# A change to a kernel

A Trainium2 kernel in Tile. Each change is traced through the code before it is run; then its result is given, and at the end why.

## The reference

~~~python
import math
import jax, jax.numpy as jnp
from jax import lax
import numpy as np
D_MODEL = 1024
BATCH = 1
SEQ = 1024
DEPTH = 1
HEAD_DIM = 64
DIL_GROUPS = ((128, 1), (512, 4), (2048, 16))
N_GROUPS = 3
HEADS_PER_GROUP = 4
N_ATTN_HEADS = N_GROUPS * HEADS_PER_GROUP
ATTN_W = N_ATTN_HEADS * HEAD_DIM
ATTN_OUT_W = HEADS_PER_GROUP * HEAD_DIM
BLK = 128
SGU_CHUNK = 128
SGU_GROUPS = 4
SGU_W = 512
SGU_GROUP_W = SGU_W // SGU_GROUPS
N_BRANCH = 2
IN_W = 3 * ATTN_W + 2 * SGU_W + N_BRANCH * D_MODEL
MEM_LEN = 256
MEM_HEADS = 4
MEM_HEAD_DIM = 128
MEM_W = MEM_HEADS * MEM_HEAD_DIM
D_FF = -(-8 * D_MODEL // (3 * 256)) * 256
EPS = 1e-6
kernel_name = "hybrid_dilated_attn_sgu_gated_block"
def rmsnorm(x, g):
    xf = x.astype(jnp.float32)
    r = lax.rsqrt(jnp.mean(xf * xf, axis=-1, keepdims=True) + EPS)
    return (xf * r * g.astype(jnp.float32)).astype(x.dtype)
def alibi_slopes_grouped():
    def pow2(n):
        start = 2.0 ** (-8.0 / n)
        return [start ** (i + 1) for i in range(n)]
    n = N_ATTN_HEADS
    if math.log2(n).is_integer():
        s = pow2(n)
    else:
        c = 2 ** int(math.floor(math.log2(n)))
        s = pow2(c) + pow2(2 * c)[0::2][: n - c]
    s = np.array(sorted(s, reverse=True), dtype=np.float32)
    return s.reshape(N_GROUPS, HEADS_PER_GROUP)
def dilated_causal_window_attention(q, k, v, slopes, window, dilation):
    B, S, H, Dh = q.shape
    n_back = window // dilation
    assert n_back <= BLK
    sub_len = -(-S // dilation)
    L = -(-sub_len // BLK) * BLK
    S_pad = L * dilation
    nb = L // BLK
    def to_blocks(t):
        t = jnp.pad(t, ((0, 0), (0, S_pad - S), (0, 0), (0, 0)))
        t = t.reshape(B, nb, BLK, dilation, H, Dh)
        return t.transpose(0, 3, 4, 1, 2, 5)
    def with_prev(t):
        prev = jnp.pad(t, ((0, 0), (0, 0), (0, 0), (1, 0), (0, 0), (0, 0)))[:, :, :, :-1]
        return jnp.concatenate([prev, t], axis=4)
    qb = to_blocks(q)
    kk = with_prev(to_blocks(k))
    vv = with_prev(to_blocks(v))
    s = jnp.einsum('brhnqd,brhnkd->brhnqk', qb, kk).astype(jnp.float32) * (Dh ** -0.5)
    steps = (np.arange(BLK)[:, None] + BLK) - np.arange(2 * BLK)[None, :]
    band = (steps >= 0) & (steps <= n_back)
    no_prev = (np.arange(nb)[:, None, None] == 0) & (np.arange(2 * BLK)[None, None, :] < BLK)
    valid = band[None] & ~no_prev
    dist = jnp.asarray((np.clip(steps, 0, None) * dilation).astype(np.float32))
    bias = -jnp.asarray(slopes)[:, None, None, None] * dist[None, None]
    s = jnp.where(jnp.asarray(valid), s + bias, -jnp.inf)
    mx = jnp.max(s, axis=-1, keepdims=True)
    e = jnp.exp(s - mx)
    den = jnp.sum(e, axis=-1, keepdims=True)
    o = jnp.einsum('brhnqk,brhnkd->brhnqd', e, vv.astype(jnp.float32)) / den
    lse = (mx + jnp.log(den))[..., 0]
    o = o.transpose(0, 3, 4, 1, 2, 5).reshape(B, S_pad, H, Dh)[:, :S]
    lse = lse.transpose(0, 3, 4, 1, 2).reshape(B, S_pad, H)[:, :S]
    return o, lse
def spatial_gating(uv, w_s, b_s, g):
    B, S, _ = uv.shape
    z = jax.nn.gelu(uv)
    u, v = jnp.split(z, 2, axis=-1)
    v = rmsnorm(v, g)
    v = v.reshape(B, S // SGU_CHUNK, SGU_CHUNK, SGU_GROUPS, SGU_GROUP_W)
    mixed = jnp.einsum('gts,bnsgc->bntgc', jnp.tril(w_s), v) + b_s.T[:, :, None]
    return u * mixed.reshape(B, S, SGU_W)
def memory_cross_attention(c, m, w_q, w_kv, w_o):
    B, S, _ = c.shape
    M = m.shape[1]
    q = (c @ w_q).reshape(B, S, MEM_HEADS, MEM_HEAD_DIM)
    kv = (m @ w_kv).reshape(B, M, 2, MEM_HEADS, MEM_HEAD_DIM)
    k, v = kv[:, :, 0], kv[:, :, 1]
    s = jnp.einsum('bshd,bmhd->bhsm', q, k).astype(jnp.float32) * (MEM_HEAD_DIM ** -0.5)
    p = jax.nn.softmax(s, axis=-1)
    o = jnp.einsum('bhsm,bmhd->bshd', p, v.astype(jnp.float32)).astype(c.dtype)
    return o.reshape(B, S, MEM_W) @ w_o
def setup_inputs(seed: int = 0) -> dict:
    key = jax.random.key(seed)
    ks = jax.random.split(key, 24)
    f32 = jnp.float32
    def nrm(k, shape, scale):
        return jax.random.normal(k, shape, f32) * scale
    def gain(k, shape):
        return 1.0 + 0.02 * jax.random.normal(k, shape, f32)
    L = DEPTH
    return {
        "x": nrm(ks[0], (BATCH, SEQ, D_MODEL), 1.0),
        "mem": nrm(ks[1], (BATCH, MEM_LEN, D_MODEL), 1.0),
        "g_mix": gain(ks[2], (L, D_MODEL)),
        "w_in": nrm(ks[3], (L, D_MODEL, IN_W), D_MODEL ** -0.5),
        "b_gate": nrm(ks[4], (L, N_BRANCH * D_MODEL), 0.1),
        "w_sgu_spatial": nrm(ks[5], (L, SGU_GROUPS, SGU_CHUNK, SGU_CHUNK), 0.5 * SGU_CHUNK ** -0.5),
        "b_sgu_spatial": 1.0 + nrm(ks[6], (L, SGU_GROUPS, SGU_CHUNK), 0.1),
        "g_sgu": gain(ks[7], (L, SGU_W)),
        "w_branch_attn": nrm(ks[8], (L, ATTN_OUT_W, D_MODEL), ATTN_OUT_W ** -0.5),
        "w_branch_sgu": nrm(ks[9], (L, SGU_W, D_MODEL), SGU_W ** -0.5),
        "w_out": nrm(ks[10], (L, D_MODEL, D_MODEL), D_MODEL ** -0.5),
        "g_cross": gain(ks[11], (L, D_MODEL)),
        "g_mem": gain(ks[12], (L, D_MODEL)),
        "w_q_cross": nrm(ks[13], (L, D_MODEL, MEM_W), D_MODEL ** -0.5),
        "w_kv_cross": nrm(ks[14], (L, D_MODEL, 2 * MEM_W), D_MODEL ** -0.5),
        "w_o_cross": nrm(ks[15], (L, MEM_W, D_MODEL), MEM_W ** -0.5),
        "g_ffn": gain(ks[16], (L, D_MODEL)),
        "w_gate_up": nrm(ks[17], (L, D_MODEL, 2 * D_FF), D_MODEL ** -0.5),
        "w_down": nrm(ks[18], (L, D_FF, D_MODEL), D_FF ** -0.5),
        "g_final": gain(ks[19], (D_MODEL,)),
    }
def reference(x, mem, g_mix, w_in, b_gate, w_sgu_spatial, b_sgu_spatial, g_sgu,
              w_branch_attn, w_branch_sgu, w_out, g_cross, g_mem, w_q_cross,
              w_kv_cross, w_o_cross, g_ffn, w_gate_up, w_down, g_final):
    B, S, D = x.shape
    slopes = alibi_slopes_grouped()
    h = x
    for l in range(DEPTH):
        a = rmsnorm(h, g_mix[l])
        proj = a @ w_in[l]
        q, k, v, uv, gl = jnp.split(
            proj, [ATTN_W, 2 * ATTN_W, 3 * ATTN_W, 3 * ATTN_W + 2 * SGU_W], axis=-1)
        q = q.reshape(B, S, N_GROUPS, HEADS_PER_GROUP, HEAD_DIM)
        k = k.reshape(B, S, N_GROUPS, HEADS_PER_GROUP, HEAD_DIM)
        v = v.reshape(B, S, N_GROUPS, HEADS_PER_GROUP, HEAD_DIM)
        outs, lses = [], []
        for gi, (win, dil) in enumerate(DIL_GROUPS):
            o, lse = dilated_causal_window_attention(
                q[:, :, gi], k[:, :, gi], v[:, :, gi], slopes[gi], win, dil)
            outs.append(o)
            lses.append(lse)
        outs = jnp.stack(outs)
        alpha = jax.nn.softmax(jnp.stack(lses), axis=0)
        y_attn = jnp.sum(alpha[..., None] * outs, axis=0).reshape(B, S, ATTN_OUT_W).astype(x.dtype)
        y_sgu = spatial_gating(uv, w_sgu_spatial[l], b_sgu_spatial[l], g_sgu[l])
        gates = jax.nn.sigmoid((gl + b_gate[l]).astype(jnp.float32)).astype(x.dtype)
        gates = gates.reshape(B, S, N_BRANCH, D)
        merged = (gates[:, :, 0] * (y_attn @ w_branch_attn[l])
                  + gates[:, :, 1] * (y_sgu @ w_branch_sgu[l]))
        h = h + merged @ w_out[l]
        c = rmsnorm(h, g_cross[l])
        m = rmsnorm(mem, g_mem[l])
        h = h + memory_cross_attention(c, m, w_q_cross[l], w_kv_cross[l], w_o_cross[l])
        f = rmsnorm(h, g_ffn[l])
        gt, up = jnp.split(f @ w_gate_up[l], 2, axis=-1)
        h = h + (jax.nn.silu(gt) * up) @ w_down[l]
    return rmsnorm(h, g_final)
_drawn_inputs = setup_inputs
def setup_inputs(seed=0):
    import zlib
    import numpy as np
    out = dict(_drawn_inputs(seed))
    spreads = {}
    factors = {'g_mix': 5.16,
     'b_gate': 3.449,
     'g_sgu': 8.0,
     'g_cross': 8.0,
     'g_mem': 8.0,
     'g_ffn': 11.137,
     'g_final': 8.031}
    for name, (base, spread) in spreads.items():
        noise = np.random.default_rng([zlib.crc32(name.encode()), seed]).standard_normal(out[name].shape)
        drawn = base * np.exp(spread * noise) if base else spread * noise
        out[name] = __import__('jax').numpy.asarray(drawn.astype(out[name].dtype))
    for name, factor in factors.items():
        out[name] = (out[name] * factor).astype(out[name].dtype)
    return out
~~~

## The kernel

This version passes the check below. Parts that the changes do not touch are left out, as marked.

~~~python
from contextlib import ExitStack
import concourse.bass as bass
import concourse.tile as tile
from concourse import mybir
from concourse.masks import make_identity
from concourse._compat import with_exitstack
F32 = mybir.dt.float32
F32R = mybir.dt.float32r
I32 = mybir.dt.int32
AF = mybir.ActivationFunctionType
ALU = mybir.AluOpType
PSUM = bass.MemoryType.PSUM
P = 128
D = 1024
S = 1024
NK = D // P
NT = S // P
HALF = 512
HD = 64
GROUPS = 3
HPG = 4
ATTN_W = 768
SGU_W = 512
MEM = 256
MH = 4
MEM_W = 512
FF = 2816
NJ = FF // P
EPS = 1e-6
MASKED = 1e30
class Order:
    def __init__(self, limit):
        self.now = 0.0
        self.limit = limit
        self.live = []
        self.waiting = []
    def spawn(self, gen, delay=0.0, key=None):
        self.waiting.append([self.now + delay, gen, key])
    def _advance(self, th):
        try:
            cost, lat = next(th[1])
            self.now += cost
            th[0] = self.now + lat
        except StopIteration:
            self.live.remove(th)
    def _chains(self):
        while True:
            while self.waiting and len(self.live) < self.limit:
                self.live.append(self.waiting.pop(0))
            for th in self.live:
                if th[0] <= self.now:
                    self._advance(th)
                    break
            else:
                return
    def run(self, main):
        for cost, _ in main:
            self.now += cost
            self._chains()
        self.join()
    def busy(self, key=None):
        return any(key is None or th[2] == key for th in self.live + self.waiting)
    def join(self, key=None):
        while self.busy(key):
            self._chains()
            if self.live:
                self.now = max(self.now, min(th[0] for th in self.live))
# ... lines 68 to 93 left out
):
    nc = tc.nc
    const = ctx.enter_context(tc.tile_pool(name="const", bufs=1))
    small = ctx.enter_context(tc.tile_pool(name="small", bufs=2))
    big = ctx.enter_context(tc.tile_pool(name="big", bufs=8))
    heap = ctx.enter_context(tc.tile_pool(name="heap", bufs=20))
    wst = ctx.enter_context(tc.tile_pool(name="wst", bufs=3))
    whl = ctx.enter_context(tc.tile_pool(name="whl", bufs=4))
    wk = ctx.enter_context(tc.tile_pool(name="wk", bufs=8))
    pp = ctx.enter_context(tc.tile_pool(name="pp", bufs=8, space=PSUM))
    dram = ctx.enter_context(tc.tile_pool(name="dram", bufs=1, space=bass.MemoryType.DRAM))
    def H(name, dt=F32, shape=(P, 1024)):
        return heap.tile(list(shape), dt, name=name, tag="h")
    def BIG(name, shape):
        return big.tile(list(shape), F32R, name=name, tag="b")
    def W(name, dt=F32, shape=(P, 512)):
        return wk.tile(list(shape), dt, name=name, tag="w")
    def PS(name="ps", shape=(P, 512)):
        return pp.tile(list(shape), F32, name=name, tag="p")
    def split(src, hi, lo, pin=False, eng=None):
        i = nc.scalar.activation(hi, src, AF.Copy)
        if pin:
            tc.keep_in_program_order(i)
        (eng or nc.vector).tensor_sub(lo, src, hi.bitcast(F32))
    def load(srcs):
        st = wst.tile([P, 1024], F32, name="wst", tag="st")
        n = 0
        for s in srcs:
            _, k, c = s.shape
            nc.sync.dma_start(st[:, n:n + k * c].rearrange("p (k c) -> p k c", c=c), s)
            n += k * c
        return st, n
    def load_split(srcs, shape, dst=None, eng=None):
        ld = load(srcs)
        yield
        st, n = ld
        if dst is None:
            wh = whl.tile([P, 1024], F32R, name="wh", tag="hi")
            wl = whl.tile([P, 1024], F32R, name="wl", tag="lo")
            dst = (wh, wl)
        split(st[:, :n], dst[0][:, :n], dst[1][:, :n], eng=eng)
        k, c = shape
        yield tuple(d[:, :n].rearrange("p (k c) -> p k c", c=c) for d in dst)
    def cols(w, c0, n, k0=0, k1=NK):
        return w[0, k0 * P:k1 * P, c0:c0 + n].rearrange("(k p) c -> p k c", p=P)
    def mm3(ps, terms, t):
        n = len(terms)
        for i, (lh, ll, rh, rl) in enumerate(terms):
            nc.tensor.matmul(ps, lhsT=lh, rhs=rh, start=(i == 0), stop=False)
            nc.tensor.matmul(ps, lhsT=lh, rhs=rl, start=False, stop=False)
            nc.tensor.matmul(ps, lhsT=ll, rhs=rh, start=False, stop=(i == n - 1))
            yield 3 * t, 0.0
    ident = const.tile([P, P], F32, name="ident")
    make_identity(nc, ident)
    def rsqrt(ss, n, count):
        t = [small.tile([P, 8], F32, name=f"rt{i}", tag=f"rt{i}")[:, :n] for i in range(3)]
        ms, y, q = t
        yi = small.tile([P, 8], I32, name="ryi", tag="ryi")[:, :n]
        nc.vector.tensor_scalar(ms, ss, 1.0 / count, EPS, op0=ALU.mult, op1=ALU.add)
        nc.vector.tensor_scalar(yi, ms.bitcast(I32), 1, None, op0=ALU.logical_shift_right)
        nc.vector.tensor_scalar(y.bitcast(I32), yi, -1, 0x5F3759DF, op0=ALU.mult, op1=ALU.add)
        for _ in range(3):
            nc.vector.tensor_mul(q, y, y)
            nc.vector.scalar_tensor_tensor(q, q, -0.5, ms, op0=ALU.mult, op1=ALU.mult)
            nc.vector.scalar_tensor_tensor(y, q, 1.5, y, op0=ALU.add, op1=ALU.mult)
        return y
    def neg_rsqrt(ss, n):
        ms = [small.tile([P, 2], F32, name=f"nm{i}", tag=f"nm{i}") for i in range(3)]
        yi = small.tile([P, 2], I32, name="nyi", tag="nyi")
        y = small.tile([P, 2], F32, name="ny", tag="ny", bufs=4)
        q = small.tile([P, 2], F32, name="nq", tag="nq")
# ... lines 165 to 177 left out
    def norm_rows(srcs, hn=None, pin=False):
        n = len(srcs)
        ss = small.tile([P, 8], F32, name="ss", tag="ss")
        hn = hn or [H("hn") for _ in srcs]
        for i, s in enumerate(srcs):
            a = nc.scalar.activation(hn[i], s, AF.Square, accum_out=ss[:, i:i + 1])
            if pin:
                tc.keep_in_program_order(a)
        r = neg_rsqrt(ss[:, :n], n)
        for i, s in enumerate(srcs):
            nc.vector.tensor_scalar(hn[i], s, r[:, i:i + 1], None, op0=ALU.mult)
        return hn
    def turn(hn, g, dst):
        for kk in range(4):
            ps = PS("psT")
            for k2 in range(2):
                for i in range(2):
                    k = 2 * kk + k2
                    nc.tensor.transpose(ps[:, k2 * 256 + i * P:k2 * 256 + (i + 1) * P],
                                        hn[i][:, k * P:(k + 1) * P], ident)
            hi, lo = dst(kk)
            for k2 in range(2):
                gc = colc[:, g + 2 * kk + k2:g + 2 * kk + k2 + 1]
                p = ps[:, k2 * 256:(k2 + 1) * 256]
                nc.scalar.activation(hi[:, k2], p, AF.Copy, scale=gc)
                nc.vector.scalar_tensor_tensor(lo[:, k2], p, gc, hi[:, k2].bitcast(F32),
                                               op0=ALU.mult, op1=ALU.subtract)
            yield 0.44, 0.3
    def norm_T(srcs, g, dst, lat=5.0, hn=None, pin=False):
        hn = norm_rows(srcs, hn, pin)
        yield 0.0, lat
        yield from turn(hn, g, dst)
    G_MIX, G_CROSS, G_MEM, G_FFN = 20, 28, 36, 44
    order = Order(4)
    T512, T256, T128 = 0.2135, 0.107, 0.107
    plan = []
    def plan_w(*items):
        plan.extend(items)
    ready_w = []
    def start_w():
        g = plan.pop(0)()
        next(g)
        return g
    def next_w(ahead=2):
        while plan and len(ready_w) < 1 + ahead:
            ready_w.append(next(start_w()))
        return ready_w.pop(0)
    def chunk(w, c0, eng=None):
        return lambda: load_split([cols(w, c0, P)], (NK, P), eng=eng)
    def chunk256(w, c0, i, eng=None):
        return lambda: load_split([cols(w, c0, 256, 4 * i, 4 * i + 4)], (4, 256), eng=eng)
    def rows(w, k):
        return lambda: load_split([w[0, k * P:(k + 1) * P, :][:, None, :]], (1, 1024))
    def qk_col(g, pr, which):
        return which * ATTN_W + (g * HPG + 2 * pr) * HD
    GATE0 = 3 * ATTN_W + 2 * SGU_W
    SGU0 = 3 * ATTN_W
    QK_PAIRS = [(g, pr) for g in range(GROUPS) for pr in range(2)]
    GATES = D // P
    for g in range(GROUPS):
        plan_w(*[chunk256(w_in, 2 * ATTN_W + g * 256, i, eng=nc.gpsimd if g < 2 else None) for i in range(2)])
    for ch in range(2):
        plan_w(*[chunk256(w_in, SGU0 + SGU_W + ch * 256, i) for i in range(2)])
    def plan_wino(w, *cs):
        plan_w(*[lambda c=c: wino_weights(w, *c) for c in cs])
    plan_wino(w_in, *[(qk_col(g, pr, 0), qk_col(g, pr, 1)) for g, pr in QK_PAIRS])
    plan_wino(w_in, *[(SGU0 + j * P, SGU0 + (j + 1) * P) for j in (0, 2)])
    plan_wino(w_in, *[(GATE0 + j * P, GATE0 + D + j * P) for j in range(GATES)])
    plan_w(*[chunk(w_kv_cross, h_ * P) for h_ in range(MH)])
    plan_w(*[chunk256(w_kv_cross, MEM_W + ch * 256, i) for ch in range(2) for i in range(2)])
    plan_w(*[chunk256(w_branch_sgu, jj * 256, 0) for jj in range(4)])
    plan_w(*[lambda q=q: load_split([cols(w_branch_attn, q * 512, 512, 0, 2)], (2, 512)) for q in range(2)])
    wo_big = []
    def wo_rows(k):
        def go():
            if k >= 4:
                return rows(w_out, k)()
            if k % 2 == 0:
                wo_big[:] = [BIG(f"wo{hl}{k}", (P, 2, 1024)) for hl in range(2)]
            return load_split([w_out[0, k * P:(k + 1) * P, :][:, None, :]], (1, 1024),
                              tuple(t[:, k % 2, :] for t in wo_big))
        return go
    plan_w(*[wo_rows(k) for k in range(NK)])
    plan_w(*[chunk(w_q_cross, h_ * P) for h_ in range(MH)])
    plan_w(*[rows(w_o_cross, k) for k in range(MH)])
    FF_GROUPS = [(j, j + 1) for j in range(0, NJ - 4, 2)] + [tuple(range(NJ - 4, NJ))]
    hm_d = dram.tile([NJ, P, S], F32, name="hm_d")
    h_d = dram.tile([NT, P, D], F32, name="h_d")
    def ff_hidden(j):
        def go():
            t = BIG("hm", (P, 2, S))
            return load_split([hm_d[j][:, None, :]], (1, S), (t[:, 0], t[:, 1]))
        return go
    plan_w(chunk(w_gate_up, 0), chunk(w_gate_up, FF))
    plan_wino(w_gate_up, *[(j * P, FF + j * P) for j in range(1, NJ)])
    for js in FF_GROUPS:
        for jj in js:
            plan_w(ff_hidden(jj), rows(w_down, jj))
    QUARTERS = (("A11", "A12"), ("A21", "A22"))
    fc, fc_big = {}, {}
    def operand(name, in_big):
        fc_big[name] = in_big
        if in_big:
            fc[name] = [BIG(f"{name}{hl}", (P, 4, HALF)) for hl in range(2)]
        else:
            fc[name] = [[H(f"{name}{hl}{kk}", F32R).rearrange("p (k t) -> p k t", k=2) for kk in range(2)]
                        for hl in range(2)]
    def fc_kk(name, hl, kk):
        return fc[name][hl][:, 2 * kk:2 * kk + 2] if fc_big[name] else fc[name][hl][kk]
    def fc_k(name, hl, k):
        return fc_kk(name, hl, k // 2)[:, k % 2]
    def a_k(half, hl, k):
        return fc_k(QUARTERS[half][k // 4], hl, k % 4)
    def sums(raw, last_big):
        for name in ("S1", "S2", "S3", "S4"):
            operand(name, name == last_big)
        late = []
        for kk in range(2):
            a11, a12, a21, a22 = [raw(n, kk) for n in ("A11", "A12", "A21", "A22")]
            def sp(src, name, eng=None, kk=kk):
                split(src, fc_kk(name, 0, kk), fc_kk(name, 1, kk), eng=eng)
            nc.vector.tensor_add(a22, a21, a22)
# ... lines 300 to 311 left out
    def wino_weights(w_all, c0, c1):
        G, _ = load([cols(w_all, c0, P)])
        U, _ = load([cols(w_all, c1, P)])
        yield
        w = {}
        def hl(src, hi, lo, names):
            split(src, hi, lo)
            for i, n in enumerate(names):
                w[n] = (hi[:, i * 512:(i + 1) * 512], lo[:, i * 512:(i + 1) * 512])
        def pair():
            return (whl.tile([P, 1024], F32R, name="wh", tag="hi"), whl.tile([P, 1024], F32R, name="wl", tag="lo"))
        hl(G, *pair(), ("B11", "B21"))
        t1 = H("t1", F32R)
        t1f = W("t1f")
        nc.vector.tensor_sub(t1f, U[:, :512], G[:, :512])
        nc.vector.tensor_sub(U[:, :512], U[:, 512:], U[:, :512])
        nc.vector.tensor_sub(G[:, :512], U[:, 512:], t1f)
        nc.vector.tensor_sub(G[:, 512:], G[:, 512:], G[:, :512])
        split(t1f, t1[:, :512], t1[:, 512:])
        w["T1"] = (t1[:, :512], t1[:, 512:])
        hl(G, H("t2h", F32R), H("t2l", F32R), ("T2", "T4"))
        hl(U, *pair(), ("T3", "B22"))
        yield w
    def prod(ps, w, b, a, first):
        for k in range(4):
            ks = slice(k * P, (k + 1) * P)
            wh, wl = w[b][0][:, ks], w[b][1][:, ks]
            ah, al = fc_k(a, 0, k), fc_k(a, 1, k)
            for i, (l, r) in enumerate(((wh, ah), (wh, al), (wl, ah))):
                nc.tensor.matmul(ps, lhsT=l, rhs=r, start=first and k == 0 and i == 0, stop=k == 3 and i == 2,
                                 skip_group_check=not first)
            yield 3 * T512, 0.0
    def wino(out):
        w = next_w(1)
        a = PS("psg")
        yield from prod(a, w, "B11", "A11", True)
        p1 = W("p1")
        nc.scalar.activation(p1, a, AF.Copy)
        b, c = PS("psb"), PS("psc")
        yield from prod(b, w, "T2", "S2", True)
        u = W("u2")
        nc.vector.tensor_add(u, p1, b)
        yield from prod(c, w, "T1", "S1", True)
        v = W("v")
        nc.vector.tensor_add(v, p1, c)
        yield from prod(a, w, "B21", "A12", False)
        out.c11(a)
        yield from prod(b, w, "T3", "S3", False)
        out.c22(v, b)
        yield from prod(c, w, "B22", "S4", False)
        out.c12(u, c)
        yield from prod(b, w, "T4", "A22", False)
        out.c21(p1, b)
    for q in QUARTERS[0] + QUARTERS[1]:
        operand(q, True)
    def featT(ps, w, t0, n):
        half, t = divmod(t0, HALF)
        return mm3(ps, [(w[0][:, k], w[1][:, k], a_k(half, 0, k)[:, t:t + n], a_k(half, 1, k)[:, t:t + n])
                        for k in range(NK)], T512 if n == 512 else T256)
    def x_sums():
        def raw(name, kk):
            t = H("raw")
            nc.gpsimd.tensor_add(t, fc_kk(name, 0, kk).bitcast(F32).rearrange("p k t -> p (k t)"),
                                 fc_kk(name, 1, kk).bitcast(F32).rearrange("p k t -> p (k t)"))
            return t.rearrange("p (k t) -> p k t", k=2)
        sums(raw, "S4")
    DIL = (1, 4, 8)
    bias, consts_ = [], {}
    colc = const.tile([P, 52], F32, name="colc")
    nmx = const.tile([P, 96], F32, name="nmx")
    den = const.tile([P, 96], F32, name="den")
    def qk_view(g, t, t0, n):
        d = DIL[g]
        return t.rearrange("p (r i) -> p i r", r=d)[:, t0 // d:(t0 + n) // d, :]
    def by_dil(g, t):
        return t.rearrange("p (i r) -> p i r", r=DIL[g])
    QSCALE = -(HD ** -0.5)
    def token_major(w, tb, ps):
        half, t = divmod(tb, 4)
        ts = slice(t * P, (t + 1) * P)
        return mm3(ps, [(a_k(half, 0, k)[:, ts], a_k(half, 1, k)[:, ts], w[k // 4][0][:, k % 4], w[k // 4][1][:, k % 4])
                        for k in range(NK)], T256)
    qk_d = dram.tile([GROUPS, 2, 2, P, S], F32, name="qk_d")
    v_d = dram.tile([GROUPS, S, 256], F32, name="v_d")
    u_d = dram.tile([4, P, S], F32, name="u_d")
    sv_d = dram.tile([NT, P, SGU_W], F32, name="sv_d")
    sig_d = dram.tile([2, GATES, P, S], F32, name="sig_d")
    ROWS = ((b_gate[0], 16), (g_sgu[0], 4), (g_mix[0], 8), (g_cross[0], 8), (g_mem[0], 8), (g_ffn[0], 8))
    def load_rows(rows_, q):
        rowc = W("rowc")
        r = 0
        for src, n in rows_:
            q.dma_start(rowc[r:r + n, :P], src.rearrange("(a p) -> a p", p=P))
            r += n
        return rowc
    def turn_rows(rowc, n, pos, neg):
        pc = PS("psc")
        nc.tensor.transpose(pc[:, :n], rowc[:n, :P], ident[:n, :n])
        nc.vector.tensor_copy(colc[:, pos], pc[:, pos])
        nc.vector.tensor_scalar(colc[:, neg], pc[:, neg], -1.0, None, op0=ALU.mult)
    def load_bias():
        two = big.tile([P, 2, 1024], F32, name="bias", tag="b")
        nc.gpsimd.dma_start(two, bias_tab[:, :2048].rearrange("p (g c) -> p g c", g=2))
        one = H("bias2", shape=(P, 512))
        nc.gpsimd.dma_start(one, bias_tab[:, 2048:2560])
        bias.extend([two[:, 0], two[:, 1], one])
    def start():
        xs = [H("xin") for _ in range(NT)]
        def load_x(*bs):
            for b in bs:
                nc.sync.dma_start(xs[b], x[0, b * P:(b + 1) * P, :])
        def norm_x(b):
            hn = H("hn")
            ss = small.tile([P, 8], F32, name="ss", tag="ss")
            nc.scalar.activation(hn, xs[b], AF.Square, accum_out=ss[:, 0:1])
            r = neg_rsqrt(ss[:, 0:1], 1)
            def scale():
                for n in range(2):
                    ns = slice(n * 512, (n + 1) * 512)
                    nc.vector.scalar_tensor_tensor(hn[:, ns], xs[b][:, ns], r[:, 0:1], gb[n],
                                                   op0=ALU.mult, op1=ALU.mult)
                return hn
            return scale
        def turn_x(hn, b):
            half, t = divmod(b, 4)
            for q in range(2):
                ps = PS("psT")
                for k in range(4):
                    nc.tensor.transpose(ps[:, k * P:(k + 1) * P], hn[:, (4 * q + k) * P:(4 * q + k + 1) * P], ident)
                hi, lo = [fc[QUARTERS[half][q]][hl][:, :, t * P:(t + 1) * P] for hl in range(2)]
                split(ps.rearrange("p (k t) -> p k t", k=4), hi, lo)
        def first(b, ps):
            for n, (al, wl) in enumerate(((0, 0), (1, 0), (0, 1))):
                for k in range(NK):
                    nc.tensor.matmul(ps, lhsT=a_k(0, al, k)[:, b * P:(b + 1) * P], rhs=ws[k // 4][wl][:, k % 4],
                                     start=n == 0 and k == 0, stop=n == 2 and k == NK - 1)
        def warm(n):
            ps = PS("warm")
            for _ in range(n):
                nc.tensor.transpose(ps[:, :P], ident, ident)
        with tc.manual_schedule():
# ... lines 453 to 461 left out
            nc.vector.memset(minus[:1, :P], -1.0)
            gb = [PS("gb") for _ in range(2)]
            warm(18)
            for n in range(2):
                nc.tensor.matmul(gb[n], lhsT=minus[:1, :P], rhs=grow[n][:1, :], start=True, stop=True)
            warm(10)
            hn = {0: norm_x(0)()}
# ... lines 469 to 477 left out
            for b in range(0, NT, 2):
                for c in range(4):
                    g, i = divmod(c, 2)
                    if b and b + 2 < NT and c < 2:
                        hn[b + 2 + i] = norm_x(b + 2 + i)()
                    if i == 0:
                        ps = PS("psv")
                    pi = ps[:, i * 256:(i + 1) * 256]
                    if b == 0 and g == 0:
                        first(i, pi)
                        if i == 0:
                            turn_x(hn.pop(1), 1)
                            hn[2] = norm_x(2)()
                            ws.append(next(w[3]))
                        else:
                            hn[3] = norm_x(3)()
                    else:
                        yield from token_major(ws[2 * g:2 * g + 2], b + i, pi)
                    if b + 2 < NT and c >= 2:
                        turn_x(hn.pop(b + 2 + i), b + 2 + i)
                    if i == 1:
                        o = vs[g][b // 4][:, (b % 4) * 256:(b % 4 + 2) * 256]
                        if g == 0:
                            nc.scalar.activation(o, ps, AF.Copy)
                        else:
                            nc.vector.tensor_copy(o, ps)
        turn_rows(load_rows(ROWS, nc.gpsimd), 52, slice(0, 20), slice(28, 52))
        for g in range(2):
            for b4 in range(2):
                store_v(g, b4, vs[g][b4])
    qk, vts, oT = {}, {}, {}
    def store_v(g, b4, t):
        nc.sync.dma_start(v_d[g, b4 * 512:(b4 + 1) * 512].rearrange("(b i) c -> i b c", i=P),
                          t.rearrange("p (b c) -> p b c", c=256))
    def proj_v(g):
        w = [next_w(), next_w()]
        for b4 in range(2):
            t = H("v")
            for b2 in range(2):
                ps = PS("psv")
                for i in range(2):
                    yield from token_major(w, 4 * b4 + 2 * b2 + i, ps[:, i * 256:(i + 1) * 256])
                nc.scalar.activation(t[:, b2 * 512:(b2 + 1) * 512], ps, AF.Copy)
            store_v(g, b4, t)
    class QK:
        def __init__(self, g, pr):
            self.g, self.pr = g, pr
            self.t = [H("q"), H("k")]
        def add(self, which, half, x_, y_):
            g = self.g
            nc.vector.tensor_add(qk_view(g, self.t[which], half * HALF, HALF), by_dil(g, x_), by_dil(g, y_))
        def q(self, half, src):
            g = self.g
            nc.scalar.activation(qk_view(g, self.t[0], half * HALF, HALF), by_dil(g, src), AF.Copy, scale=QSCALE)
        def store(self, which):
            nc.sync.dma_start(qk_d[self.g, self.pr, which], self.t[which])
        def c11(self, a):
            self.q(0, a)
        def c22(self, v, b):
            self.add(1, 1, v, b)
        def c12(self, u, c):
            self.add(1, 0, u, c)
            self.store(1)
        def c21(self, p1, b):
            nc.vector.tensor_add(p1, p1, b)
            self.q(1, p1)
            self.store(0)
    class Act:
        def __init__(self, func, dst, bias_=(None, None)):
            self.func, self.dst, self.bias = func, dst, bias_
            self.t = [H("act") for _ in range(2)]
        def put(self, which, half, src):
            kw = {} if self.bias[which] is None else {"bias": self.bias[which]}
            nc.scalar.activation(self.t[which][:, half * HALF:(half + 1) * HALF], src, self.func, **kw)
        def add(self, which, half, x_, y_):
            nc.vector.tensor_add(x_, x_, y_)
            self.put(which, half, x_)
        def c11(self, a):
            self.put(0, 0, a)
        def c22(self, v, b):
            self.add(1, 1, v, b)
        def c12(self, u, c):
            self.add(1, 0, u, c)
            nc.scalar.dma_start(self.dst[1], self.t[1])
        def c21(self, p1, b):
            self.add(0, 1, p1, b)
            nc.scalar.dma_start(self.dst[0], self.t[0])
    def gate_bias(which, j):
        return colc[:, which * 8 + j:which * 8 + j + 1]
# ... lines 567 to 583 left out
    def units(g):
        if g == 0:
            return [[(0, (0,))]] + [[(b, (b - 1, b))] for b in range(1, 8)]
        if g == 1:
            its = []
            for r in (0, 2):
                its.append([(2 * r, (2 * r,)), (2 * r + 2, (2 * r + 2,))])
                its.append([(2 * r + 1, (2 * r, 2 * r + 1))])
                its.append([(2 * r + 3, (2 * r + 2, 2 * r + 3))])
            return its
        return [[(b, (b,)), (b + 1, (b + 1,))] for b in range(0, 8, 2)]
    def attn_it(g, pr, it, st):
# ... lines 596 to 599 left out
        T = W("T")
# ... lines 601 to 614 left out
        for (b, kbs, hh, c0, n, S_ps) in lay:
# ... lines 616 to 624 left out
        for j in range(c // P):
            nc.tensor.transpose(E_ps[:, j * P:(j + 1) * P], T[:, j * P:(j + 1) * P], ident)
        ET = W("ET")
        st["n"] += 1
        if st["n"] % 2:
            nc.scalar.activation(ET[:, :c], E_ps[:, :c], AF.Copy)
        else:
            nc.vector.tensor_copy(ET[:, :c], E_ps[:, :c])
        yield c / P * 0.107, 1.4
        for (b, kbs, hh, c0, n, _) in sorted(lay, key=lambda l: l[0]):
            q4, ob = divmod(b, 4)
            if q4 not in st:
                st[q4] = [PS("psO"), 0]
            O = st[q4][0]
            for j, kb in enumerate(kbs):
                v = vt[kb // 4][:, (kb % 4) * 256 + (2 * pr + hh) * HD:(kb % 4) * 256 + (2 * pr + hh + 1) * HD]
                nc.tensor.matmul(O[hh * HD:(hh + 1) * HD, ob * P:(ob + 1) * P], lhsT=v,
                                 rhs=ET[:, c0 + j * P:c0 + (j + 1) * P],
                                 start=(j == 0), stop=(j == len(kbs) - 1))
            st[q4][1] += 1
            if st[q4][1] == 8:
# ... lines 646 to 648 left out
                if d == 1:
                    o = o[:, :, q4 * 512:(q4 + 1) * 512]
                else:
                    o = o[:, q4 * nr:(q4 + 1) * nr, :]
                nc.scalar.activation(o, O.rearrange("p (r i) -> p r i", r=nr), AF.Copy)
        yield c / P * 0.2, 0.0
    def spawn_attn():
        its = [(g, pr) for g in range(GROUPS) for pr in range(2)]
        def add(i):
            if i < len(its):
                load_qk(*its[i])
            yield 0.0, 0.0
        for i, (g, pr) in enumerate(its):
            st = {"n": 0}
            for n, it in enumerate(units(g)):
                order.spawn(attn_it(g, pr, it, st), delay=1.5, key="attn%d" % g)
                if n == 4:
                    order.spawn(add(i + 2), key="load")
            if pr == 1:
                order.spawn(stats(g), key="stats")
        order.spawn(combine(), key="combine")
    vt_s = []
    def sv(tb, c0=0, n=512):
        return vt_s[tb // 4][:, tb % 4, c0:c0 + n]
    ssv = const.tile([P, 16], F32, name="ssv")
    rsv = const.tile([P, 8], F32, name="rsv")
    def proj_sv(ch):
        w = [next_w(), next_w()]
        for b4 in range(2):
            t = H("sv")
            for b2 in range(2):
                ps = PS("psv")
                for i in range(2):
                    yield from token_major(w, 4 * b4 + 2 * b2 + i, ps[:, i * 256:(i + 1) * 256])
                nc.scalar.activation(t[:, b2 * 512:(b2 + 1) * 512], ps, AF.Gelu_apprx_tanh)
                junk = W("junk")
                for i in range(2):
                    tb = 4 * b4 + 2 * b2 + i
                    nc.scalar.activation(junk[:, i * 256:(i + 1) * 256],
                                         t[:, (2 * b2 + i) * 256:(2 * b2 + i + 1) * 256], AF.Square,
                                         accum_out=ssv[:, ch * 8 + tb:ch * 8 + tb + 1])
            nc.sync.dma_start(sv_d[4 * b4:4 * b4 + 4, :, ch * 256:(ch + 1) * 256].rearrange("b i c -> i b c"),
                              t.rearrange("p (b c) -> p b c", c=256))
        if ch == 1:
            nc.vector.tensor_add(ssv[:, :8], ssv[:, :8], ssv[:, 8:])
            nc.vector.tensor_copy(rsv, rsqrt(ssv[:, :8], 8, SGU_W))
    def sgu_start():
        ws_f = W("wsf")
        nc.sync.dma_start(ws_f.rearrange("p (g s) -> p g s", g=4), w_sgu_spatial[0].rearrange("g t s -> t g s"))
        for g in range(4):
            nc.gpsimd.affine_select(ws_f[:, g * P:(g + 1) * P], ws_f[:, g * P:(g + 1) * P], pattern=[[-1, P]],
                                    compare_op=ALU.is_ge, fill=0.0, base=0, channel_multiplier=1)
        sguc = H("sguc")
        consts_["sguc"] = sguc
        nc.sync.dma_start(sguc[:, 512:1024], bass.AP(tensor=b_sgu_spatial.tensor, offset=b_sgu_spatial.offset,
                                                     ap=[[0, P], [1, 512]]))
        yield 0.0, 4.0
        ps = PS("pst")
        for g in range(4):
            nc.tensor.transpose(ps[:, g * P:(g + 1) * P], ws_f[:, g * P:(g + 1) * P], ident)
        nc.vector.tensor_copy(sguc[:, :512], ps)
        yield 0.43, 0.0
    def sgu_load():
        for half in range(2):
            nc.gpsimd.dma_start(vt_s[half], sv_d[4 * half:4 * half + 4].rearrange("b i c -> i b c"))
    def sgu_norm():
        for tb in range(NT):
            nc.vector.tensor_scalar(sv(tb), sv(tb), rsv[:, tb:tb + 1], None, op0=ALU.mult)
    yS, yA = [], []
    def spatial():
        sguc = consts_["sguc"]
        for g in range(4):
# ... lines 721 to 724 left out
            for half in range(2):
                ps = PS("psm")
                for i in range(4):
                    tb = half * 4 + i
                    nc.tensor.matmul(ps[:, i * P:(i + 1) * P], lhsT=sv(tb, g * P, P),
                                     rhs=sguc[:, g * P:(g + 1) * P], start=True, stop=True)
                m = W("m")
                bsb = sguc[:, 512 + g * P:512 + (g + 1) * P][:, None, :].to_broadcast([P, 4, P])
                nc.vector.scalar_tensor_tensor(m.rearrange("p (a t) -> p a t", a=4),
                                               ps.rearrange("p (a t) -> p a t", a=4), colc[:, 16 + g:17 + g], bsb,
                                               op0=ALU.mult, op1=ALU.add)
                hs = slice(half * HALF, (half + 1) * HALF)
                nc.vector.tensor_mul(m, m, ut[:, hs])
                split(m, yh[:, hs], yl[:, hs])
                yield 0.86, 0.0
            yS.append((yh, yl))
    sc_d = dram.tile([GROUPS, 2, HPG, S], F32, name="sc_d")
    wt_d = dram.tile([GROUPS, HPG, S], F32, name="wt_d")
    def comb(i):
        return consts_["comb"][:64, i * 64:(i + 1) * 64]
# ... lines 745 to 749 left out
        ps = PS("pst")
# ... lines 751 to 797 left out
    def branch_sgu(jj):
        wb = next_w(1)
        t = big.tile([P, 2, 1024], F32, name="mg", tag="b")
# ... lines 801 to 803 left out
        for half in range(2):
# ... lines 805 to 815 left out
        for half in range(2):
# ... lines 817 to 831 left out
    def mem_norm():
        mt = [H("mem") for _ in range(2)]
        junk = H("junk")
        ss = small.tile([P, 8], F32, name="ss", tag="ss")
# ... lines 836 to 871 left out
    def half_tiles(dst, half, name):
        dst[half] = [[BIG(f"{name}{half}{hl}{kq}", (P, 4, HALF)) for kq in range(2)] for hl in range(2)]
    def norm_half(dst, half, i, g, name):
        if i == 0:
            half_tiles(dst, half, name)
        tb = half * 4 + 2 * i
        yield from norm_T(h[tb:tb + 2], g, lambda kk: tuple(
            dst[half][hl][kk // 2][:, 2 * (kk % 2):2 * (kk % 2) + 2, i * 256:(i + 1) * 256] for hl in range(2)),
            pin=half == 0)
    def f_rhs(f, hl, k):
        return f[hl][k // 4][:, k % 4]
    def out_proj():
# ... lines 884 to 900 left out
        for tb in range(NT):
# ... lines 902 to 917 left out
    def q_proj(half):
        order.join("c%d" % half)
        if half == 0:
            wqs.extend(next_w(0) for _ in range(MH))
        qT[half] = [[H("qTh", F32R), H("qTl", F32R)] for _ in range(2)]
        for hh in range(MH):
            ps = PS("psq")
            c = cT[half]
            yield from mm3(ps, [(wqs[hh][0][:, k], wqs[hh][1][:, k], f_rhs(c, 0, k), f_rhs(c, 1, k))
                                for k in range(NK)], T512)
            split(ps, *[t[:, (hh % 2) * 512:(hh % 2 + 1) * 512] for t in qT[half][hh // 2]])
    sc = float(P) ** -0.5
    oc = {}
    def cross_it(half, hp, t4, st):
        kT, vm = mem_["kT"], mem_["vm"]
        ps = PS("pss")
# ... lines 934 to 939 left out
        mx = small.tile([P, 8], F32, name="cmx", tag="cmx", bufs=4)
# ... lines 941 to 943 left out
        E = W("cE")
# ... lines 945 to 976 left out
    def spawn_cross(half):
        for hp in range(2):
            st = {}
            for t4 in range(4):
                order.spawn(cross_it(half, hp, t4, st), delay=1.5, key="x%d" % half)
# ... lines 982 to 1008 left out
    def norm_ff(half, i):
        src = h[half * 4 + 2 * i:half * 4 + 2 * i + 2]
        ss = small.tile([P, 8], F32, name="ss", tag="ss")
# ... lines 1012 to 1044 left out
        for half in range(2):
# ... lines 1046 to 1058 left out
    class Hidden:
        def __init__(self, j):
            self.j = j
            self.t = H("hmf")
        def c11(self, a):
            nc.scalar.activation(self.t[:, :HALF], a, AF.Silu)
        def c22(self, v, b):
            self.up = v
            nc.vector.tensor_add(v, v, b)
        def c12(self, u, c):
            nc.vector.tensor_add(u, u, c)
            nc.vector.tensor_mul(self.t[:, :HALF], self.t[:, :HALF], u)
        def c21(self, p1, b):
            t = self.t[:, HALF:]
            nc.vector.tensor_add(p1, p1, b)
            nc.scalar.activation(t, p1, AF.Silu)
            nc.vector.tensor_mul(t, t, self.up)
            nc.sync.dma_start(hm_d[self.j], self.t)
    def down(js, final=False):
        if final:
            ng = H("ng")
            ap = bass.AP(tensor=g_final.tensor, offset=g_final.offset, ap=[[0, P], [1, D]])
            tc.keep_in_program_order(nc.scalar.dma_start(ng, ap))
            nc.gpsimd.tensor_scalar(ng, ng, -1.0, None, op0=ALU.mult)
        if js[0] == 0:
            for tb in range(NT):
                h[tb] = H("h")
                nc.sync.dma_start(h[tb], h_d[tb])
        wd = []
        for jj in js:
            hm[jj] = next_w(2)
            wd.append(next_w(2))
        for tb in range(NT):
            ts = slice(tb * P, (tb + 1) * P)
            if final:
                y = H("y")
                ss = small.tile([P, 8], F32, name="ss", tag="ss")
            last = final and tb == NT - 1
            pieces = ((0, 512), (512, 256), (768, 256)) if last else ((0, 512), (512, 512))
            for i, (c0, n) in enumerate(pieces):
                ns = slice(c0, c0 + n)
                ps = PS("psd")[:, :n]
                yield from mm3(ps, [(hm[j][0][:, 0, ts], hm[j][1][:, 0, ts], w[0][:, 0, ns], w[1][:, 0, ns])
                                    for j, w in zip(js, wd)], n / 512 * T512)
                nc.vector.tensor_add(h[tb][:, ns], h[tb][:, ns], ps)
                if final:
                    nc.scalar.activation(y[:, ns], h[tb][:, ns], AF.Square, accum_out=ss[:, i:i + 1])
            if not final:
                continue
            nc.vector.tensor_add(ss[:, 4:5], ss[:, 0:1], ss[:, 1:2])
            if last:
                nc.vector.tensor_add(ss[:, 4:5], ss[:, 4:5], ss[:, 2:3])
            r = neg_rsqrt(ss[:, 4:5], 1)
            for n in range(2):
                ns = slice(n * 512, (n + 1) * 512)
                if last:
                    nc.vector.scalar_tensor_tensor(y[:, ns], h[tb][:, ns], r[:, 0:1], ng[:, ns],
                                                   op0=ALU.mult, op1=ALU.mult)
                    nc.sync.dma_start(out[0, tb * P:(tb + 1) * P, ns], y[:, ns])
                else:
                    nc.scalar.activation(y[:, ns], h[tb][:, ns], AF.Copy, scale=r[:, 0:1])
                    nc.gpsimd.tensor_mul(y[:, ns], y[:, ns], ng[:, ns])
            if not last:
                nc.sync.dma_start(out[0, tb * P:(tb + 1) * P, :], y)
    def main():
        yield from start()
        x_sums()
        yield from proj_v(2)
        for ch in range(2):
            yield from proj_sv(ch)
        for g, pr in QK_PAIRS:
            yield from wino(QK(g, pr))
        for j in (0, 2):
            yield from wino(Act(AF.Gelu_apprx_tanh, (u_d[j], u_d[j + 1])))
        for j in range(GATES):
            if j == GATES - 1:
                order.spawn(mem_norm(), key="mem")
            yield from wino(Act(AF.Sigmoid, (sig_d[0, j], sig_d[1, j]), (gate_bias(0, j), gate_bias(1, j))))
        vt_s.extend(big.tile([P, 4, SGU_W], F32, name="sv", tag="b") for _ in range(2))
        with tc.manual_schedule():
            load_qk(0, 0)
            load_bias()
            yield from mem_kv(0)
            sgu_load()
            yield from mem_kv(1)
            load_qk(0, 1)
            order.spawn(sgu_start(), key="sgu")
            yield from mem_kv(2)
            spawn_attn()
            yield from mem_kv(3)
        sgu_norm()
# ... lines 1150 to 1176 left out
    def pow2(n):
        start = 2.0 ** (-8.0 / n)
        return [start ** (i + 1) for i in range(n)]
# ... lines 1180 to 1196 left out
_INS = ["x", "mem", "g_mix", "w_in", "b_gate", "w_sgu_spatial", "b_sgu_spatial", "g_sgu", "w_branch_attn",
        "w_branch_sgu", "w_out", "g_cross", "g_mem", "w_q_cross", "w_kv_cross", "w_o_cross", "g_ffn",
        "w_gate_up", "w_down", "g_final"]
_OUTS = [((1, S, D), "float32")]
def kernel(**inputs):
# ... lines 1202 to 1209 left out
    for name in _INS + list(consts):
        a = _np.ascontiguousarray(inputs[name] if name in inputs else consts[name])
        arrays[f"in_{name}_dram"] = a
        args.append(nc.dram_tensor(f"in_{name}_dram", a.shape, _mybir.dt.from_np(a.dtype), kind="ExternalInput").ap())
    for i, (shape, dtype) in enumerate(_OUTS):
        dt = _mybir.dt.from_np(_np.dtype(dtype))
        args.append(nc.dram_tensor(f"out_{i}_dram", shape, dt, kind="ExternalOutput").ap())
# ... lines 1217 to 1221 left out
~~~

## The check

Each version is built for the chip and then run in the instruction-level simulator with its race detector on. The run must end, and the outputs must be finite and agree with the reference within bounds. A version can fail by a data race, a semaphore race, a deadlock, NaN or inf, wrong values, a read of memory that it has not written, or a refusal by the build. The simulator fills memory that was never written with NaN and refuses most reads of bytes that still belong to an earlier tile. Tile gives a tile its slot at its first write; tiles of one tag take their slots in the order in which the code first writes them, while other ready work may be reordered; a deadlock over slots is found when the kernel is built. The race detector takes semaphore waits and drains, with what follows from them, as order. Queue order serves between TensorE's matmuls and transposes, except in the row-tile case below; on another engine it does not order a compute instruction's write after an earlier compute instruction's read, whatever the distance. It also counts as data races, when nothing orders them, two engines on one PSUM bank and 32-partition quadrant, reads included; two matmuls from different row tiles of one tiling mode into one bank and quadrant; and two Pool instructions in which different Q7 cores both read or both write the same 16 partitions, the cores being counted from each operand's start partition. A wait on an engine's compute instruction covers its earlier compute instructions. Most reads of SBUF or PSUM bytes last written under another tensor's name are refused, padding included.

## Change 1, to the kernel above

~~~diff
--- before.py
+++ after.py
@@ -236,8 +236,7 @@
     GATES = D // P
     for g in range(GROUPS):
         plan_w(*[chunk256(w_in, 2 * ATTN_W + g * 256, i, eng=nc.gpsimd if g < 2 else None) for i in range(2)])
-    for ch in range(2):
-        plan_w(*[chunk256(w_in, SGU0 + SGU_W + ch * 256, i) for i in range(2)])
+    plan_w(lambda: rows_weights(w_in, SGU0 + SGU_W))
     def plan_wino(w, *cs):
         plan_w(*[lambda c=c: wino_weights(w, *c) for c in cs])
     plan_wino(w_in, *[(qk_col(g, pr, 0), qk_col(g, pr, 1)) for g, pr in QK_PAIRS])
@@ -361,6 +360,69 @@
         yield from prod(c, w, "B22", "S4", False)
         out.c12(u, c)
         yield from prod(b, w, "T4", "A22", False)
+        out.c21(p1, b)
+    def rows_weights(w_all, c0):
+        def part(k0, c):
+            return load([cols(w_all, c, 256, k0, k0 + 4)])[0]
+        G0, U0, U1 = part(0, c0), part(0, c0 + 256), part(4, c0 + 256)
+        yield
+        w = {}
+        def hl(src, name, heap_):
+            if heap_:
+                w[name] = (H("rwh", F32R), H("rwl", F32R))
+            else:
+                w[name] = (whl.tile([P, 1024], F32R, name="wh", tag="hi"),
+                           whl.tile([P, 1024], F32R, name="wl", tag="lo"))
+            split(src, *w[name])
+        hl(G0, "B11", False)
+        nc.vector.tensor_sub(G0, U0, G0)
+        hl(U1, "B22", False)
+        nc.vector.tensor_sub(U0, U1, U0)
+        nc.vector.tensor_sub(U1, U1, G0)
+        hl(U1, "T2", True)
+        hl(G0, "T1", True)
+        G1 = part(4, c0)
+        hl(G1, "B21", False)
+        nc.vector.tensor_sub(G1, G1, U1)
+        hl(U0, "T3", True)
+        hl(G1, "T4", False)
+        yield w
+    def prod_rows(ps, w, b, a, first):
+        for t in range(4):
+            p = ps[t // 2][:, (t % 2) * 256:(t % 2 + 1) * 256]
+            for k in range(4):
+                wh, wl = [x_[:, k * 256:(k + 1) * 256] for x_ in w[b]]
+                ah, al = [fc_k(a, hl, k)[:, t * P:(t + 1) * P] for hl in range(2)]
+                for i, (l, r) in enumerate(((ah, wh), (ah, wl), (al, wh))):
+                    nc.tensor.matmul(p, lhsT=l, rhs=r, start=first and t % 2 == 0 and k == 0 and i == 0,
+                                     stop=k == 3 and i == 2, skip_group_check=not first or t % 2 == 1)
+                yield 3 * T256, 0.0
+    def wino_rows(out):
+        w = next_w(0)
+        def two(make, name):
+            return [make(name) for _ in range(2)]
+        def plus(d, x_, y_):
+            for i in range(2):
+                nc.vector.tensor_add(d[i], x_[i], y_[i])
+        a = two(PS, "psg")
+        yield from prod_rows(a, w, "B11", "A11", True)
+        p1 = two(W, "p1")
+        for i in range(2):
+            nc.scalar.activation(p1[i], a[i], AF.Copy)
+        b, c = two(PS, "psb"), two(PS, "psc")
+        yield from prod_rows(b, w, "T2", "S2", True)
+        u = two(W, "u2")
+        plus(u, p1, b)
+        yield from prod_rows(c, w, "T1", "S1", True)
+        v = two(W, "v")
+        plus(v, p1, c)
+        yield from prod_rows(a, w, "B21", "A12", False)
+        out.c11(a)
+        yield from prod_rows(b, w, "T3", "S3", False)
+        out.c22(v, b)
+        yield from prod_rows(c, w, "B22", "S4", False)
+        out.c12(u, c)
+        yield from prod_rows(b, w, "T4", "A22", False)
         out.c21(p1, b)
     for q in QUARTERS[0] + QUARTERS[1]:
         operand(q, True)
@@ -510,7 +572,7 @@
         nc.sync.dma_start(v_d[g, b4 * 512:(b4 + 1) * 512].rearrange("(b i) c -> i b c", i=P),
                           t.rearrange("p (b c) -> p b c", c=256))
     def proj_v(g):
-        w = [next_w(), next_w()]
+        w = [next_w(0), next_w(0)]
         for b4 in range(2):
             t = H("v")
             for b2 in range(2):
@@ -672,24 +734,30 @@
         return vt_s[tb // 4][:, tb % 4, c0:c0 + n]
     ssv = const.tile([P, 16], F32, name="ssv")
     rsv = const.tile([P, 8], F32, name="rsv")
-    def proj_sv(ch):
-        w = [next_w(), next_w()]
-        for b4 in range(2):
+    class SV:
+        def put(self, ch, half, src):
             t = H("sv")
             for b2 in range(2):
-                ps = PS("psv")
+                o = t[:, b2 * 512:(b2 + 1) * 512]
+                nc.scalar.activation(o, src[b2], AF.Gelu_apprx_tanh)
                 for i in range(2):
-                    yield from token_major(w, 4 * b4 + 2 * b2 + i, ps[:, i * 256:(i + 1) * 256])
-                nc.scalar.activation(t[:, b2 * 512:(b2 + 1) * 512], ps, AF.Gelu_apprx_tanh)
-                junk = W("junk")
-                for i in range(2):
-                    tb = 4 * b4 + 2 * b2 + i
-                    nc.scalar.activation(junk[:, i * 256:(i + 1) * 256],
-                                         t[:, (2 * b2 + i) * 256:(2 * b2 + i + 1) * 256], AF.Square,
+                    tb = 4 * half + 2 * b2 + i
+                    nc.scalar.activation(src[b2][:, i * 256:(i + 1) * 256], o[:, i * 256:(i + 1) * 256], AF.Square,
                                          accum_out=ssv[:, ch * 8 + tb:ch * 8 + tb + 1])
-            nc.sync.dma_start(sv_d[4 * b4:4 * b4 + 4, :, ch * 256:(ch + 1) * 256].rearrange("b i c -> i b c"),
+            nc.scalar.dma_start(sv_d[4 * half:4 * half + 4, :, ch * 256:(ch + 1) * 256].rearrange("b i c -> i b c"),
                               t.rearrange("p (b c) -> p b c", c=256))
-        if ch == 1:
+        def add(self, ch, half, x_, y_):
+            for a, b in zip(x_, y_):
+                nc.vector.tensor_add(a, a, b)
+            self.put(ch, half, x_)
+        def c11(self, a):
+            self.put(0, 0, a)
+        def c22(self, v, b):
+            self.add(1, 1, v, b)
+        def c12(self, u, c):
+            self.add(1, 0, u, c)
+        def c21(self, p1, b):
+            self.add(0, 1, p1, b)
             nc.vector.tensor_add(ssv[:, :8], ssv[:, :8], ssv[:, 8:])
             nc.vector.tensor_copy(rsv, rsqrt(ssv[:, :8], 8, SGU_W))
     def sgu_start():
@@ -1124,8 +1192,7 @@
         yield from start()
         x_sums()
         yield from proj_v(2)
-        for ch in range(2):
-            yield from proj_sv(ch)
+        yield from wino_rows(SV())
         for g, pr in QK_PAIRS:
             yield from wino(QK(g, pr))
         for j in (0, 2):
~~~

### Trace

1. The hunks in diff order.
 - Plan: the four `chunk256` items for the sv weights become one `rows_weights` item.
 - `rows_weights`: four `st` tiles (3 slots), four `hi`/`lo` pairs (4 slots each), six `h` tiles (20 slots).
 - `prod_rows` and `wino_rows`: six PSUM tiles of tag `p` (8 banks), six `w` tiles (8 slots).
 - `proj_v`: `next_w(0)` in place of `next_w()`.
 - `SV` replaces `proj_sv`: `h` tile `sv`, columns of `ssv`, squares written over `src`, and the `sv_d` store moved to the scalar queue.
 - `main`: one `wino_rows(SV())`.

2. Item bookkeeping. `start` consumes four items as `ws`; some of its lines are left out. `proj_v(2)` calls `next_w(0)` twice, each loading one item if none is ready, which accounts for chunks five and six. `wino_rows` calls `next_w(0)` and gets `rows_weights`: `start_w` runs it to the bare `yield`, and the next `next` reaches `yield w`. The first QK `next_w(1)` then loads two wino items. Four items and four pops became one item and one pop, so later consumers stay aligned.

3. Weight algebra against `wino_weights`. G0=B11, U0=B12, U1=B22.
 - `tensor_sub(G0, U0, G0)` gives B12-B11 = T1.
 - `hl(U1, "B22")` comes before any change to U1.
 - `tensor_sub(U0, U1, U0)` gives B22-B12 = T3.
 - `tensor_sub(U1, U1, G0)` gives B22-T1 = T2.
 - G1=B21 is split first and then becomes B21-T2 = T4.

 All seven operands match the old ones. B11 is split before G0 is overwritten, and Tile tracks that write after read.

4. Staging slots. G0, U0 and U1 fill three; is the fourth load, G1, stuck? G0 is last read by `hl(G0, "T1", True)`, which is written before `G1 = part(4, c0)`. That split needs only heap slots, while U1 and U0 keep theirs. G0's slot frees without needing G1.

5. `hi`/`lo` slots. B11 and B22 take two beside the two chunks of `proj_v(2)`. B21 and T4 take those chunks' slots once the `proj_v` matmuls, written earlier, have finished. Those matmuls do not depend on `rows_weights`. The next wino items are requested only after all of `prod_rows` has been emitted. No cycle.

6. Heap. S1, S2 and S3 take 4 tiles each = 12. S4 is BIG and must wait for a tag `b` slot. The eight quarter tiles fill that tag, and `token_major` in `proj_v(2)` still reads A21. Could S4's sources keep heap slots and starve the new tiles? Part of `sums` is left out; S4 has two halves of kk, so about two raw sources would be held, giving 14. The `v` tiles come before the T tiles in order and are freed by their stores. T2, T1 and T3 add 6, making 20. The `sv` tile needs a 21st only if S4 is still unwritten. S4 waits on the `proj_v(2)` matmuls, which no T or `sv` tile blocks, and `wino_rows` never reads A21. After S4 the count is 18 plus one or two `sv`. The following wino phase holds 12+6+2 = 20, as before. No cycle appears.

7. PSUM and `w`. `two(PS)` three times gives 6 of 8 banks; `p1`, `u2` and `v` give 6 of 8 `w` slots. `proj_v`'s `psv` banks are evacuated by earlier code. Both fit.

8. Accumulation bits.
 - First pass, t=0: k=0, i=0 has `start` and clears the bank's bits, as the Trainium skill's PSUM page says for the whole 2 KiB bank. Columns 0..255 then accumulate through 12 matmuls.
 - t=1: every matmul has start False. Columns 256..511 have clear bits, so the first one overwrites and the rest add. A start here would have cleared t=0's bits, and the later B21 pass would then overwrite instead of adding; the condition `t % 2 == 0` avoids that.
 - t=2 starts the other bank, and t=3 follows like t=1.
 - Second pass (`first` False): all bits are set and everything adds. Bank b gets T2, T3 and T4.

 Can t=1 run before t=0's start? It reads the same weight tiles. The activation blocks are in order: A11 by turn, and each S tile in the heap by one split covering all tokens. TensorE takes both in program order, and matmuls complete in that order, so the clear comes first.

9. Shapes. `part` gives [128, 4*256] and `x_[:, k*256:(k+1)*256]` picks one k. The stationary operand is [128, 128 tokens], the moving one [128, 256], the output [128, 256] in `ps[t//2]` at `(t%2)*256`. Each output is 1 KiB inside one bank. Operands are F32R tiles written by `split`, as in `token_major`.

10. Combination. u = p1+T2S2 and v = p1+T1S1. C22 = v+b after T3, C12 = u+c after B22, C21 = p1+b after T4, the same order as `wino`. The copies `p1` come before the B21 pass touches `a`, and u is taken before T3 accumulates. `tensor_add` has one SBUF and one PSUM input, which is legal.

11. `SV` indices. c11 → ch 0, half 0; c22 → ch 1, half 1; c12 → ch 1, half 0; c21 → ch 0, half 1. Rows of C are token halves (A11/A12 are half 0) and columns are the 256-wide halves at c0 and c0+256. `tb = 4*half + 2*b2 + i` equals 4*half+t. `ssv` column `ch*8+tb` is written 16 times over all 16 columns before the sum in c21.

12. Squares over `src`. Is a later reader spoiled? For c11, `src` is PSUM `a`, whose last product B21 is already done; nothing reads `a` afterwards. An ACT write to PSUM in F32 is legal. v and u are dead after their adds, and p1 is overwritten only in c21. The Square reads `o`, written by the Gelu that read `src`, so the dependency chain orders it after that read. The second `i` touches the other 256 columns.

13. The store. `nc.scalar.dma_start` is HWDGE, a plain F32 copy of the same shape as before. `sgu_load` reads `sv_d` on gpsimd; the tile is tracked, so it waits on the four stores. The four regions (2 halves × 2 channel blocks) cover `sv_d`.

14. Precision. The extra additions of the seven-product form are those already used for q, k, u and the gates from the same activations. Splits keep hi and lo, so the error stays near F32.

15. Forecast. No fault was found. The riskiest new access is the half-bank accumulation in `prod_rows`, closed by `start=first and t % 2 == 0 and k == 0 and i == 0`. Next is heap pressure with S4 pending, closed by `wino_rows` using no A21. A residual risk is the left-out part of `sums` and `start`. The version is expected to pass.

Verdict before the run: it passes the check (chance of passing: 87 in 100).

### Result

The version passed the check.

## Why change 1 passed

A near version gave wrong values:

~~~text
output 0 (1, 1024, 1024): relative error 8.597e-01 (under 2e-2 is asked for); farthest at (0, 293, 24): -21.290006637573242 for 28.5986328125
~~~

From that version to this one:

~~~diff
--- before.py
+++ after.py
@@ -395,6 +395,6 @@
                 ah, al = [fc_k(a, hl, k)[:, t * P:(t + 1) * P] for hl in range(2)]
                 for i, (l, r) in enumerate(((ah, wh), (ah, wl), (al, wh))):
-                    nc.tensor.matmul(p, lhsT=l, rhs=r, start=first and k == 0 and i == 0, stop=k == 3 and i == 2,
-                                     skip_group_check=not first)
+                    nc.tensor.matmul(p, lhsT=l, rhs=r, start=first and t % 2 == 0 and k == 0 and i == 0,
+                                     stop=k == 3 and i == 2, skip_group_check=not first or t % 2 == 1)
                 yield 3 * T256, 0.0
     def wino_rows(out):
~~~

`prod_rows` puts two token blocks in one PSUM bank: t=0 and t=1 share `ps[0]`, t=2 and t=3 share `ps[1]`, 256 columns each. The deciding rule is on the Trainium skill's PSUM page: a matmul with `first_mm` clears the has_written bits of the whole 2 KiB bank in the quadrants written, while one without it adds where the bit is set and overwrites where it is clear.

In the near version `start=first and k == 0 and i == 0` fires for every t. The start at t=1 clears the bits of t=0's finished columns and leaves their data. The later pass with `first` False, for instance `prod_rows(a, w, "B21", "A12", False)`, then overwrites at its first matmul on those columns. For `a` that loses B11·A11 in blocks 0 and 2. In bank b, T2·S2 is lost from C22 and C21; in c, T1·S1 from C12.

The message reports only a wrong output, relative error 8.597e-01, farthest at token 293. That token lies in block 2, an even t, which agrees, though the message names no matmul. With `t % 2 == 0`, t=1 finds clear bits, overwrites once and sets them, so t=0's bits survive. Nothing else differs except the widened `skip_group_check`.

The trace in hindsight. The forecast was right. Step 8 decided it: it named the bank-wide clear, the overwrite in the B21 pass and the condition that prevents both, which is what the near run shows. Step 6 rested partly on a guess, "about two raw sources would be held", because part of `sums` is left out. Step 2 leaned on the unseen lines of `start` for its four items. The pass settles, for the build and simulator, the doubts over heap slots, staging slots and item alignment; it settles nothing about a chip.

To carry over. When several accumulation groups share one PSUM bank in the same quadrants and a later pass adds to all of them, check that only the first matmul issued there carries start, since each start clears the bits of the neighbouring columns too.
